# A change to a kernel

A Trainium2 kernel in raw Bass. Each change is traced through the code before it is run; then its result is given, and at the end why.

## The inputs

From the reference program:

~~~python
D_MODEL = 1024
BATCH = 1
SEQ = 1024
DEPTH = 1
DEC_BATCH = 8
DEC_SEQ = 1
PAST_LEN = 2048
PAGE_SIZE = 128
NSA_HEADS = 8
NSA_KV_HEADS = 2
NSA_GROUP = NSA_HEADS // NSA_KV_HEADS
HEAD_DIM = 64
ROPE_DIM = HEAD_DIM // 4
ROPE_THETA = 500000.0
CMP_BLOCK = 32
CMP_STRIDE = 16
SEL_BLOCK = 64
SEL_TOPN = 16
WINDOW = 512
Q_BLOCK = 128
FORCE_BONUS = 1000.0
N_NSA_ROWS = 4
DN_HEADS = 4
DN_HEAD_DIM = 128
DN_WIDTH = DN_HEADS * DN_HEAD_DIM
DN_CONV = 4
DN_CHUNK = 64
N_GROUPS = 4
EXPERTS_PER_GROUP = 8
N_EXPERTS = N_GROUPS * EXPERTS_PER_GROUP
TOP_K = 2
D_EXPERT = 512
MOE_BLOCK = 128
EPS = 1e-6
NSA_Q_COLS = NSA_HEADS * HEAD_DIM
NSA_KV_COLS = NSA_KV_HEADS * HEAD_DIM
SPLIT_SIZES = (NSA_Q_COLS,) + (NSA_KV_COLS,) * 6 + (NSA_HEADS * 3, 3 * DN_WIDTH, DN_HEADS, DN_HEADS, DN_WIDTH, D_MODEL, D_MODEL)
IN_COLS = sum(SPLIT_SIZES)
kernel_name = 'hybrid_nsa_gdn_hmoe_step'
~~~

The reference program's inputs, by name, type and shape:

~~~text
x_prompt: float32 [1, 1024, 1024]
x_sample: float32 [8, 1, 1024]
cache_nsa: float32 [1, 160, 128, 4, 2, 64]
page_table: int32 [8, 16]
state_win: float32 [1, 8, 512, 2, 2, 64]
state_dn_conv: float32 [1, 8, 3, 1536]
state_dn_S: float32 [1, 8, 4, 128, 128]
norm_mix: float32 [1, 1024]
w_in: float32 [1, 1024, 5408]
q_norm: float32 [1, 64]
k_norm: float32 [1, 3, 64]
cmp_pos: float32 [1, 2, 32, 64]
w_cmp: float32 [1, 2, 32, 64, 64]
dn_conv_w: float32 [1, 4, 1536]
dn_A_log: float32 [1, 4]
dn_dt_bias: float32 [1, 4]
dn_norm: float32 [1, 128]
w_proj_a: float32 [1, 512, 1024]
w_proj_b: float32 [1, 512, 1024]
w_out: float32 [1, 1024, 1024]
norm_ffn: float32 [1, 1024]
w_router_g: float32 [1, 1024, 4]
b_router_g: float32 [1, 4]
w_router_e: float32 [1, 1024, 32]
b_router_e: float32 [1, 32]
w_gate: float32 [1, 32, 1024, 512]
w_up: float32 [1, 32, 1024, 512]
w_down: float32 [1, 32, 512, 1024]
~~~

## The kernel

This version passes the check below. Parts that the changes do not touch are left out, as marked.

~~~python
from contextlib import ExitStack
import numpy as np
import concourse.bass as bass
from concourse import mybir
F32 = mybir.dt.float32
I32 = mybir.dt.int32
ALU = mybir.AluOpType
ACT = mybir.ActivationFunctionType
AX = mybir.AxisListType
P = 128
D = 1024
KD = D // P
# ... lines 13 to 31 left out
MAXBLK = 48
# ... lines 33 to 36 left out
def constants():
# ... lines 38 to 46 left out
    put("ident", np.eye(P))
# ... lines 48 to 82 left out
CONST, WHERE = constants()
# ... lines 84 to 128 left out
def block_norm(nc, L, PS, C, x_p, x_s, gain, hT):
    ctx = ExitStack()
    with ctx:
# ... lines 132 to 185 left out
        def _(pe):
            for t, n in enumerate(rows):
# ... lines 188 to 190 left out
                for k in range(KD):
                    ins = nc.tensor.transpose(PS[2 * (t % 2) + k // 4][:, (k % 4) * P:(k % 4) * P + n],
                                              xn[0:n, t % 2, k * P:(k + 1) * P], C["ident"][0:n, 0:n])
# ... lines 194 to 221 left out
        for c, (pieces, _) in enumerate(loads):
# ... lines 223 to 267 left out
        self.engine, self.semaphore, self.n = engine, semaphore, 0
# ... lines 269 to 272 left out
def block_conv(nc, L, PS, C, state_conv, conv_w, dnT, convT, out_conv_p, out_conv_s):
# ... lines 274 to 276 left out
    with ctx:
# ... lines 278 to 300 left out
        def _(pe):
            pe.wait_ge(rows_loaded, 32)
            for c in range(NC):
                ins = nc.tensor.transpose(PS[0][:, c * NR:(c + 1) * NR], rows[0:NR, c * P:(c + 1) * P], C["ident"][0:NR, 0:NR])
            ins.then_inc(rows_tp, 1)
            for c in range(NC):
                ins = nc.tensor.transpose(PS[1 + c // 4][0:3 + TS, (c % 4) * P:(c % 4 + 1) * P], dnT[:, c, TP - 3:TT], C["ident"][:, :])
# ... lines 308 to 360 left out
        def _(pool):
# ... lines 362 to 368 left out
            for u, (c, j, t0, n) in enumerate(units):
                if u >= 2:
                    pool.wait_ge(bcast_done, u - 1)
                if j < 2:
                    ins = nc.gpsimd.tensor_tensor(diag[:, u % 2], C["ident"].unsqueeze(1).to_broadcast([P, 4, P]),
                                                  rn[:, 32 * j + c:32 * j + 32:8].unsqueeze(2).to_broadcast([P, 4, P]), ALU.mult)
                else:
                    ins = nc.gpsimd.tensor_tensor(diag[0:TS, u % 2, 0, 0:TS], C["ident"][0:TS, 0:TS],
# ... lines 377 to 423 left out
def block_delta(nc, L, PS, C, dnT, ab, S_out):
    ctx = ExitStack()
    with ctx:
# ... lines 427 to 435 left out
        tg, D1, D2, Tm, Wb, wT, vnew, S, o, Bf = (t(n, H4) for n in ("tg", "D1", "D2", "T", "W", "wT", "vnew", "S", "o", "B_first"))
# ... lines 437 to 451 left out
        def _(pe):
# ... lines 453 to 459 left out
            def rows(c):
# ... lines 461 to 463 left out
                for h in heads:
                    nc.tensor.transpose(PS[0][:, hs[h]], dnT[:, 4 + h, tok(c)], C["ident"])
                for h in heads:
                    ins = nc.tensor.transpose(PS[1][:, hs[h]], dnT[:, 8 + h, tok(c)], C["ident"])
# ... lines 468 to 474 left out
            def queries_and_first(c):
# ... lines 476 to 480 left out
                for h in heads:
                    ins = nc.tensor.transpose(PS[3][:, hs[h]], Bf[:, h, :], C["ident"])
# ... lines 483 to 540 left out
        def _(pool):
# ... lines 542 to 549 left out
            def start(c):
# ... lines 551 to 559 left out
                nc.gpsimd.tensor_tensor(Tm[:, :, :], bc(C["ident"]), Bf[:, :, :], ALU.subtract).then_inc(t_init, 1)
# ... lines 561 to 571 left out
        def _(dve):
# ... lines 573 to 599 left out
            def first_and_queries(c):
                i = c % 2
                dve.wait_ge(first_tp, c + 1)
                nc.vector.scalar_tensor_tensor(Um[i][:, :, :], v4(PS[3]), -1.0, bc(C["ident"]), ALU.mult, ALU.add).then_inc(tu_done, 1)
# ... lines 604 to 681 left out
            sp.wait_ge(s_ready, NT + 1)
            sp.dma_start(S_out.rearrange("h d e -> d h e"), S[:, :, :]).then_inc(s_stored, 16)
            sp.wait_ge(s_stored, 16)
def block_delta_sample(nc, L, PS, C, state_S, dnT, ab_s, Os, S_out):
    ctx = ExitStack()
    with ctx:
        sem = L.signals.named("e_")
        S_loaded = sem("S_loaded")
        S_stored = [sem("S_stored0"), sem("S_stored1")]
        diag_done, row_done, row_ready, kS_done, v_ready, vdiag_done, vb_done, T1_done, S_ready, o_done, o_copied, otp_done, dve_step = map(
            sem, ("diag", "row", "row_ready", "kS", "v_ready", "vdiag", "vb", "T1", "S_ready", "o", "o_copied", "otp", "dve_step"))
        t = Region(L, A_OA, A_FREE + 14336)
        S0 = t("S0", [P, TS, DH, P])
        S1 = t("S1", [P, 2, DH, P])
        diag = t("diag", [P, 2, DH, P])
        T1 = t("T1", [P, DH, P])
        rdiag = t("rdiag", [TS, 2, DH, TS])
        row = t("row", [P, 2, DH, TS])
        bg = t("bg", [P, DH, TS])
        bv = t("bv", [P, DH, TS])
        kx = t("kx", [P, DH, TS])
        vn = t("vn", [P, DH, TS])
        oT = t("oT", [P, DH, TS])
        q, k, v = (dnT[:, 4 * i:4 * i + 4, TP:TT] for i in range(3))
        block = ctx.enter_context(nc.Block())
        @block.sync
        def _(sp):
            sp.dma_start(S0[:, 0:4], state_S[0:4].rearrange("b h d e -> d b h e")).then_inc(S_loaded, 16)
            sp.dma_start(S0[:, 4:8], state_S[4:8].rearrange("b h d e -> d b h e")).then_inc(S_loaded, 16)
            for b in range(TS):
                sp.wait_ge(S_ready, b + 1)
                sp.dma_start(S_out[b].rearrange("h d e -> d h e"), S1[:, b % 2]).then_inc(S_stored[b % 2], 16)
            for s in S_stored:
                sp.wait_ge(s, 16 * (TS // 2))
        @block.gpsimd
        def _(pool):
            for i in range(2):
                nc.gpsimd.tensor_tensor(rdiag[:, i], C["ident"][0:TS, 0:TS].unsqueeze(1).to_broadcast([TS, DH, TS]),
                                        ab_s[0:TS, 0, 4 * i:4 * i + 4].unsqueeze(2).to_broadcast([TS, DH, TS]), ALU.mult).then_inc(diag_done, 1)
            pool.wait_ge(v_ready, 1)
            for b in range(TS):
                if b >= 2:
                    pool.wait_ge(vb_done, b - 1)
                nc.gpsimd.tensor_tensor(diag[:, b % 2], C["ident"].unsqueeze(1).to_broadcast([P, DH, P]),
                                        vn[:, :, b].unsqueeze(2).to_broadcast([P, DH, P]), ALU.mult).then_inc(vdiag_done, 1)
        @block.tensor
        def _(pe):
            def read_state(b):
                pe.wait_ge(S_ready, b + 1)
                for h in range(DH):
                    ins = nc.tensor.matmul(PS[2][:, h * TS + b:h * TS + b + 1], S1[:, b % 2, h, :], q[:, h, b:b + 1], start=True, stop=True)
# ... lines 733 to 738 stand in the diff
                    ins = nc.tensor.matmul(PS[0][:, h * TS + b:h * TS + b + 1], S0[:, b, h, :], k[:, h, b:b + 1], start=True, stop=True)
            ins.then_inc(kS_done, 1)
            for b in range(TS):
                pe.wait_ge(vdiag_done, b + 1)
                if b >= 2:
                    pe.wait_ge(T1_done, b - 1)
                nc.tensor.matmul(PS[(1, 5)[b % 2]][:, :], C["ones"], diag[:, b % 2].rearrange("p h n -> p (h n)"), start=True, stop=True).then_inc(vb_done, 1)
                if b >= 1:
                    read_state(b - 1)
            read_state(TS - 1)
            pe.wait_ge(o_copied, 1)
            for h in range(DH):
                ins = nc.tensor.transpose(PS[4][0:TS, h * P:(h + 1) * P], oT[:, h, :], C["ident"])
            ins.then_inc(otp_done, 1)
        @block.scalar
        def _(act):
            act.wait_ge(row_done, 1)
            nc.scalar.activation(row[:, 0], PS[3][:, 0:32].rearrange("p (h b) -> p h b", h=DH), ACT.Exp).then_inc(row_ready, 1)
            nc.scalar.copy(row[:, 1], PS[3][:, 32:64].rearrange("p (h b) -> p h b", h=DH)).then_inc(row_ready, 1)
        @block.vector
        def _(dve):
            step = Steps(dve, dve_step)
            dve.wait_ge(row_ready, 2)
            nc.vector.tensor_tensor(bg[:, :, :], row[:, 0], row[:, 1], ALU.mult)
            step(nc.vector.tensor_tensor(bv[:, :, :], v, row[:, 1], ALU.mult))
            dve.wait_ge(kS_done, 1)
            step(nc.vector.tensor_tensor(kx[:, :, :], PS[0][:, 0:DH * TS].rearrange("p (h b) -> p h b", h=DH), bg[:, :, :], ALU.mult))
            nc.vector.tensor_tensor(vn[:, :, :], bv[:, :, :], kx[:, :, :], ALU.subtract).then_inc(v_ready, 1)
            for b in range(TS):
                if b >= 2:
                    dve.wait_ge(S_stored[b % 2], 16 * (b // 2))
                    dve.wait_ge(o_done, b - 1)
                nc.vector.tensor_tensor(S1[:, b % 2], S0[:, b], row[:, 0, :, b].unsqueeze(2).to_broadcast([P, DH, P]), ALU.mult)
                dve.wait_ge(vb_done, b + 1)
                if b:
                    dve.wait_ge(S_ready, b)
                nc.vector.tensor_tensor(T1[:, :, :], PS[(1, 5)[b % 2]][:, :].rearrange("p (h n) -> p h n", h=DH), k[:, :, b].unsqueeze(2).to_broadcast([P, DH, P]), ALU.mult).then_inc(T1_done, 1)
                dve.wait_ge(T1_done, b + 1)
                nc.vector.tensor_tensor(S1[:, b % 2], S1[:, b % 2], T1[:, :, :], ALU.add).then_inc(S_ready, 1)
            dve.wait_ge(o_done, TS)
            nc.vector.tensor_copy(oT[:, :, :], PS[2][:, 0:32].rearrange("p (h b) -> p h b", h=DH)).then_inc(o_copied, 1)
            dve.wait_ge(otp_done, 1)
            nc.vector.tensor_copy(Os[:, :], PS[4][0:TS, :])
def block_delta_gate(nc, L, PS, C, dnT, Os, R, Rs, dn_norm, obT):
    ctx = ExitStack()
    with ctx:
        sem = L.signals.named("h_")
        loaded, silu_done, zg_done, sq_done, ss_done, mean_done, r_done, y_done, tp_done, copied, dve_step = map(
            sem, ("loaded", "silu", "zg", "sq", "ss", "mean", "r", "y", "tp", "copied", "dve_step"))
        sq = L.at("h_sq", A_OA, [P, 2, DH, P])
# ... lines 789 to 836 left out
        def _(pe):
            for c, n, o, z in tiles:
# ... lines 839 to 841 left out
                for h in range(DH):
                    ins = nc.tensor.transpose(PS[c % 2][:, h * P:h * P + n], y[0:n, c % 2, h, :], C["ident"][0:n, 0:n])
                ins.then_inc(tp_done, 1)
GROUPS = ((Q0, 8, 0), (KS0, 2, 8), (KW0, 2, 10))
def block_qk(nc, L, PS, C, q_norm, k_norm, state_win, R, Rs, gates_p, gates_s, qT, kT, kv_p, kv_s, win_p, win_s):
    ctx = ExitStack()
    with ctx:
# ... lines 849 to 894 left out
            dve.wait_ge(loaded, 48)
            nc.vector.tensor_scalar(gain[:, 0, :], gain[:, 0, :], HD ** -0.5, None, ALU.mult).then_inc(gain_ready, 1)
            for c, n, x in cases:
                dve.wait_ge(sq_done, c + 1)
                nc.vector.tensor_reduce(ss[0:n, c, :], sq[0:n, c % 2], AX.X, ALU.add).then_inc(ss_done, 1)
            dve.wait_ge(ss_done, NT + 1)
            for n, a, b in spans:
                nc.vector.tensor_scalar(mean[0:n, a:b, :], ss[0:n, a:b, :], 1.0 / HD, EPS, ALU.mult, ALU.add).then_inc(mean_done, 1)
            dve.wait_ge(r_done, 2)
            for c, n, x in cases:
                for at, h, slot in GROUPS:
                    ins = nc.vector.tensor_tensor(heads(x, at, h), heads(x, at, h), r[0:n, c, slot:slot + h].unsqueeze(2).to_broadcast([n, h, HD]), ALU.mult)
                ins.then_inc(x_done, 1)
            dve.wait_ge(xg_done, NT + 1)
            for i, (at, h, slot) in enumerate(GROUPS):
                for n, t0, t1, x in ((P, 0, NT, R[:, :, at:at + h * HD]), (TS, NT, NT + 1, Rs[:, at:at + h * HD].unsqueeze(1))):
                    x = x.rearrange("p t (h d) -> p t h d", d=HD)
                    nt = t1 - t0
                    cos, sin = (C[k][0:n, ROT * t0:ROT * t1].rearrange("p (t d) -> p t d", d=ROT).unsqueeze(2).to_broadcast([n, nt, h, ROT]) for k in ("cos", "sin"))
                    a, b = x[:, :, :, 0:ROT], x[:, :, :, ROT:2 * ROT]
                    ra, rb, rc, rd = (t[0:n, 0:nt, 0:h, :] for t in rot)
                    nc.vector.tensor_tensor(ra, a, cos, ALU.mult)
                    nc.vector.tensor_tensor(rb, b, sin, ALU.mult)
                    nc.vector.tensor_tensor(rc, b, cos, ALU.mult)
                    step(nc.vector.tensor_tensor(rd, a, sin, ALU.mult))
                    nc.vector.tensor_tensor(a, ra, rb, ALU.subtract)
                    ins = nc.vector.tensor_tensor(b, rc, rd, ALU.add)
                    ins.then_inc(rope_done, 1)
                    dve.wait_ge(rope_done, 2 * i + (1 if t0 == 0 else 2))
            for c, n, x in cases:
                dve.wait_ge(tp_done, 2 * c + 2)
                nc.vector.tensor_copy(kT[:, :, c * P:c * P + n], PS[2 * (c % 2) + 1][:, :].rearrange("p (j n) -> p j n", j=4)[:, :, 0:n]).then_inc(dve_copied, 1)
        @block.tensor
        def _(pe):
            pe.wait_ge(rope_done, 6)
            for c, n, x in cases:
                if c >= 2:
                    pe.wait_ge(act_copied, c - 1)
                for j in range(4):
                    pair = x[:, j * P:(j + 1) * P]
                    ins = nc.tensor.transpose(PS[2 * (c % 2)][:, j * P:j * P + n], pair, C["ident"][0:n, 0:n])
                ins.then_inc(tp_done, 1)
                if c >= 2:
                    pe.wait_ge(dve_copied, c - 1)
                for j, at in enumerate((KS0, KW0, KC0, VC0)):
                    ins = nc.tensor.transpose(PS[2 * (c % 2) + 1][:, j * P:j * P + n], x[:, at:at + P], C["ident"][0:n, 0:n])
                ins.then_inc(tp_done, 1)
        @block.scalar
        def _(act):
            nc.scalar.activation(gates_p[:, :, :], R[:, :, NG0:RAB], ACT.Sigmoid)
            nc.scalar.activation(gates_s[:, :], Rs[:, NG0:RAB], ACT.Sigmoid)
# ... lines 946 to 951 stand in the diff
            for a in range(2):
                engine.dma_start(W[64 * t:64 * t + 64, i, :, a, :],
                                 w_cmp[i, 16 * a:16 * a + 16].rearrange("(q t) d e -> t d q e", t=2)[t]).then_inc(loaded, 16)
def block_compress_prompt(nc, L, PS, C, cmp_pos, w_cmp, kT, cpos, kv_cmp):
    ctx = ExitStack()
    with ctx:
        sem = L.signals.named("m_")
        pos_loaded, pos_tp, pos_copied, w_loaded, pair_loaded, half_done, x_copied, kv_done, c_done, c_copied, twin_ready = map(
            sem, ("pos_loaded", "pos_tp", "pos_copied", "w_loaded", "pair_loaded", "half", "x_copied", "kv", "c", "c_copied", "twin"))
        Wg = L.at("m_wg", A_MID, [P, 2, 16, 2, 64])
        W = L.at("m_w", A_OA, [P, 2, 8, 2, 64])
        T = Region(L, A_FREE, A_SMALL)
        pos = T("m_pos", [32, P])
        posT = T("m_posT", [P, 32])
        X = T("m_X", [P, 2, 2, 64])
        twin = T("m_twin", [P, 64])
        block = ctx.enter_context(nc.Block())
        @block.sync
        def _(sp):
            sp.dma_start(pos[:, :], cmp_pos.rearrange("i (q t) d -> (i q) (t d)", t=2)).then_inc(pos_loaded, 16)
            for i in range(2):
                for g in range(2):
                    for a in range(2):
                        sp.dma_start(Wg[64 * g:64 * g + 64, i, :, a, :], w_cmp[i, 16 * a:16 * a + 16].rearrange("l d e -> d l e")).then_inc(w_loaded, 16)
        @block.scalar
        def _(act):
            load_pair_weights(nc, act, w_cmp, W, pair_loaded)
            act.wait_ge(half_done, 1)
            v = PS[8].rearrange("p (b n) -> p b n", b=8)[:, 2:4, 0:128].rearrange("p g (i n) -> p g i n", i=2)
            nc.scalar.copy(X[64:P, :, :, 0:NCP], v[64:P, :, :, 1:NCP + 1]).then_inc(x_copied, 1)
        @block.tensor
# ... lines 983 to 988 stand in the diff
                    for g in range(2):
                        rows = slice(64 * g, 64 * g + 64)
                        ins = nc.tensor.matmul(PS[2 + g][:, 64 * i:64 * i + 64], Wg[rows, i, l, :, :].rearrange("p a e -> p (a e)"),
                                               kT[rows, 2 + i, l:l + 16 * NCP + 1:16], start=(l == 0), stop=(l == 15))
            ins.then_inc(half_done, 1)
            pe.wait_ge(pos_copied, 1)
            pe.wait_ge(pair_loaded, 128)
            for i in range(2):
                for q in range(16):
                    ins = nc.tensor.matmul(PS[1][:, 64 * i:64 * i + 64], posT[:, 16 * i + q:16 * i + q + 1].to_broadcast([P, P]), W[:, i, q % 8, q // 8, :],
                                           start=(q == 0), stop=(q == 15))
            ins.then_inc(c_done, 1)
            pe.wait_ge(x_copied, 2)
            pe.wait_ge(twin_ready, 1)
            for i in range(2):
                for g in range(2):
                    ins = nc.tensor.matmul(PS[4][0:NCP, P * i + 64 * g:P * i + 64 * g + 64], X[:, g, i, 0:NCP], twin[:, :], start=True, stop=True)
            ins.then_inc(kv_done, 1)
        @block.vector
        def _(dve):
            nc.vector.tensor_tensor(twin[:, :], C["ident"][:, 0:64], C["ident"][:, 64:P], ALU.add).then_inc(twin_ready, 1)
            dve.wait_ge(pos_tp, 1)
            nc.vector.tensor_copy(posT[:, :], PS[0][:, 0:32]).then_inc(pos_copied, 1)
            dve.wait_ge(half_done, 1)
            v = PS[8].rearrange("p (b n) -> p b n", b=8)[:, 2:4, 0:128].rearrange("p g (i n) -> p g i n", i=2)
            nc.vector.tensor_copy(X[0:64, :, :, 0:NCP], v[0:64, :, :, 0:NCP]).then_inc(x_copied, 1)
            dve.wait_ge(c_done, 1)
            for i in range(2):
                nc.vector.tensor_copy(cpos[:, i, :].rearrange("p (g e) -> p g e", g=2),
                                      PS[1][:, 64 * i:64 * i + 64].unsqueeze(1).to_broadcast([P, 2, 64])).then_inc(c_copied, 1)
            dve.wait_ge(c_copied, 2)
            dve.wait_ge(kv_done, 1)
            for i in range(2):
                nc.vector.tensor_tensor(kv_cmp[0:NCP, i, :], PS[4][0:NCP, P * i:P * i + P], cpos[0:NCP, i, :], ALU.add)
def block_cmp_norm(nc, L, PS, C, k_gain, n, B, kc, kcT, base, end, bank=0):
    ctx = ExitStack()
    with ctx:
        sem = L.signals.named(f"r{B}_")
        loaded, mean_done, r_done, k_ready, tp_done, copied, dve_step = map(sem, ("loaded", "mean", "r", "k_ready", "tp", "copied", "dve_step"))
        T = Region(L, base, end)
        gain = T("r_gain", [P, HD])
        sq = T("r_sq", [P, 2 * B, HD])
        mean, r = T("r_mean", [P, 2 * B]), T("r_r", [P, 2 * B])
        rot = [T(f"r_rot{i}", [P, 2 * B, ROT]) for i in range(4)]
        x = kc.rearrange("p b (g d) -> p (b g) d", d=HD)
        block = ctx.enter_context(nc.Block())
        @block.sync
        def _(sp):
            sp.dma_start(gain[:, :], k_gain.unsqueeze(0).to_broadcast([P, HD])).then_inc(loaded, 16)
        @block.gpsimd
        def _(pool):
            pool.wait_ge(mean_done, 1)
            nc.gpsimd.tensor_tensor(r[0:n, :], mean[0:n, :], C["mhalf"][0:n, 0:1].to_broadcast([n, 2 * B]), ALU.pow).then_inc(r_done, 1)
        @block.vector
        def _(dve):
            step = Steps(dve, dve_step)
            step(nc.vector.tensor_tensor(sq[0:n], x, x, ALU.mult))
            step(nc.vector.tensor_reduce(mean[0:n, :], sq[0:n], AX.X, ALU.add))
            nc.vector.tensor_scalar(mean[0:n, :], mean[0:n, :], 1.0 / HD, EPS, ALU.mult, ALU.add).then_inc(mean_done, 1)
            dve.wait_ge(r_done, 1)
            dve.wait_ge(loaded, 16)
            step(nc.vector.tensor_tensor(x, x, r[0:n, :].unsqueeze(2).to_broadcast([n, 2 * B, HD]), ALU.mult))
            step(nc.vector.tensor_tensor(x, x, gain[0:n, :].unsqueeze(1).to_broadcast([n, 2 * B, HD]), ALU.mult))
            cos, sin = (C[k][0:n, :].unsqueeze(1).to_broadcast([n, 2 * B, ROT]) for k in ("ccos", "csin"))
            a, b = x[:, :, 0:ROT], x[:, :, ROT:2 * ROT]
            ra, rb, rc, rd = (t[0:n] for t in rot)
            nc.vector.tensor_tensor(ra, a, cos, ALU.mult)
            nc.vector.tensor_tensor(rb, b, sin, ALU.mult)
            nc.vector.tensor_tensor(rc, b, cos, ALU.mult)
            step(nc.vector.tensor_tensor(rd, a, sin, ALU.mult))
            nc.vector.tensor_tensor(a, ra, rb, ALU.subtract)
            nc.vector.tensor_tensor(b, rc, rd, ALU.add).then_inc(k_ready, 1)
            for s in range(B):
                dve.wait_ge(tp_done, s + 1)
# ... lines 1063 to 1068 stand in the diff
                    pe.wait_ge(copied, s - 1)
                nc.tensor.transpose(PS[bank + s % 2][:, 0:n], kc[:, s, :], C["ident"][0:n, 0:n]).then_inc(tp_done, 1)
def block_attend_prompt(nc, L, PS, C, qT, kT, kcT, kv_cmp, R, gates, oaT):
    NWT = WIN // P
    SEL, WINB, CMP, PW = 0, TP, TP + (NWT + 1) * P, TP + (NWT + 1) * P + 64
    RING = 5
    ctx = ExitStack()
    with ctx:
        sem = L.signals.named("a_")
        sel_s, win_s, sel_max, win_max, sel_exp, win_exp, sel_scaled, win_scaled, tp_done, act_pt, dve_pt, pv_done, o_ready, o_copied, dve_step = map(
            sem, ("sel_s", "win_s", "sel_max", "win_max", "sel_exp", "win_exp", "sel_scaled", "win_scaled",
                  "tp", "act_pt", "dve_pt", "pv", "o_ready", "o_copied", "dve_step"))
        T = Region(L, A_MID - 2 * TT * 4, A_OA)
        T2 = Region(L, A_FREE, A_SMALL)
        Pb = [T("a_P0", [P, 2, PW]), T2("a_P1", [P, 2, PW])]
        PT = [T(f"a_PT{n}", [P, 4 * P]) for n in range(RING)]
        small = T2("a_small", [P, 2, 4, 6])
        units = [(i, j) for i in range(NT) for j in range(4)]
        def window(i):
            return max(0, i - NWT)
        def halves(i):
            sel = [(g, SEL + k * P, P, 0, k) for k in range(i + 1) for g in range(2)]
            lo = window(i)
            win = [(g, WINB + (k - lo) * P, P, 1, k) for k in range(lo, i + 1) for g in range(2)]
            win += [(g, CMP, NCP, 2, 0) for g in range(2)]
            return [[b[n:n + 4] for n in range(0, len(b), 4)] for b in (sel, win)]
        S = PS[8].rearrange("p (s n) -> p s n", s=4)[:, 0:2, :]
        first_quad, win_quad = [], []
        n = 0
        for i, j in units:
            a, b = halves(i)
            first_quad.append(n)
            win_quad.append(n + len(a))
            n += len(a) + len(b)
        first_quad.append(n)
        block = ctx.enter_context(nc.Block())
        @block.tensor
        def _(pe):
            def keys(u, branch, first, done):
                i, j = units[u]
                width = (i + 1 - first) * P
                for c0 in range(0, width, 512):
                    w = min(512, width - c0)
                    masks = []
                    if c0 + w == width:
                        masks.append((w - P, "causal"))
                    if branch == 1 and i - first == NWT and c0 == 0:
                        masks.append((0, "edge"))
                    for g in range(2):
                        rows = slice(64 * g, 64 * g + 64)
                        ins = nc.tensor.matmul(S[:, g, c0:c0 + w], qT[rows, j, i * P:(i + 1) * P],
                                               kT[rows, branch, first * P + c0:first * P + c0 + w], start=True, stop=not masks)
                    for g in range(2):
                        for m, (at, name) in enumerate(masks):
                            ins = nc.tensor.matmul(S[:, g, c0 + at:c0 + at + P], C["ident"], C[name], start=False, stop=(m == len(masks) - 1))
# ... lines 1124 to 1129 left out
            def win_scores(u):
# ... lines 1131 to 1136 left out
                for g in range(2):
                    ins = nc.tensor.matmul(S[:, g, 640:640 + NCP], C["ident"], C["cmpmask"][:, 64 * i:64 * i + NCP], start=False, stop=True)
                ins.then_inc(win_s, 1)
            def turn(f, quad, u):
                if f >= 2:
                    pe.wait_ge((act_pt, dve_pt)[f % 2], (f - 2) // 2 + 1)
                for k, (g, at, keys, _, _) in enumerate(quad):
                    ins = nc.tensor.transpose(PS[4 + f % 2][0:keys, k * P:(k + 1) * P], Pb[u % 2][:, g, at:at + keys], C["ident"])
# ... lines 1145 to 1294 left out
def block_window_keys(nc, L, PS, C, state_win, page_table, qT, kT, gates_s, qbd, snew, g64, pages, sw):
    ctx = ExitStack()
    with ctx:
# ... lines 1298 to 1319 left out
        def _(pe):
            pe.wait_ge(loaded, 16 * TS)
            for b in range(TS):
                if b >= 4:
                    pe.wait_ge((act_copied, dve_copied)[b % 2], (b - 4) // 2 + 1)
                for t in range(WIN // P):
                    ins = nc.tensor.transpose(PS[b % 4][:, t * P:(t + 1) * P], kw[:, b, t, :], C["ident"])
# ... lines 1327 to 1349 left out
def block_cache_keys(nc, L, PS, C, cache, pages, w_cmp, cpos, qbd, kcs, vcs):
    HP = NPAGE // 2
    ctx = ExitStack()
    with ctx:
# ... lines 1354 to 1419 left out
        def _(pe):
            def turn(b, n):
# ... lines 1422 to 1428 left out
                for k in range(4):
                    ins = nc.tensor.transpose(PS[4 + n % 2][:, k * P:(k + 1) * P], stage[s % 3][:, 4 * (q % 2) + k, q // 2, :], C["ident"])
# ... lines 1431 to 1472 left out
        def _(dve):
            nc.vector.tensor_tensor(twin[:, :], C["ident"][:, 0:64], C["ident"][:, 64:P], ALU.add).then_inc(twin_ready, 1)
            copies(dve, 1, dve_copied)
def block_attend_sample(nc, L, PS, C, cache, pages, state_win, kcsT, vcs, qbd, snew, g64, sw, Rs, oaT):
    ctx = ExitStack()
    with ctx:
        sem = L.signals.named("b_")
        v_loaded, pool_v_loaded, vw_loaded = sem("v_loaded"), sem("pool_v_loaded"), sem("vw_loaded")
        c_done, grouped, g_copied, imp_done, ct_done, ct_copied, pd_done, pd_copied, pt_done, act_pt, dve_pt, o_done = map(
            sem, ("c", "grouped", "g_copied", "imp", "ct", "ct_copied", "pd", "pd_copied", "pt", "act_pt", "dve_pt", "o"))
        max_done, exp_done, p_ready, pg_ready, dve_step, pd_ready, o_copied, otp_done = map(
            sem, ("max", "exp", "p_ready", "pg_ready", "dve_step", "pd_ready", "o_copied", "otp"))
        X = Region(L, A_R, A_RS)
        v_lo = X("b_vlo", [P, 4, NPAGE, P])
        ss = X("b_ss", [64, PAST + 1])
        PT = X("b_PT", [P, NPAGE, 64])
        wT = X("b_wT", [P, WIN // P, 64])
        pc, pcg, pgT, pcT = X("b_pc", [64, P]), X("b_pcg", [64, P]), X("b_pgT", [P, 64]), X("b_pcT", [P, 64])
        score, top, msk = X("b_score", [64, 3, 40]), X("b_top", [64, 2, 8]), X("b_msk", [64, 40])
        st, pdd, pd = X("b_st", [64, 16]), X("b_pdd", [64, 2, 64]), X("b_pd", [TS, 2, 64])
        v_hi = L.at("b_vhi", A_DN, [P, 4, NPAGE, P])
        vw_lo = L.at("b_vwlo", A_DN + 32768, [P, TS - 1, WIN // P, P])
        vw_hi = X("b_vwhi", [P, 1, WIN // P, P])
        osb = X("b_o", [NH, TS, P])
        NW = WIN // P
        block = ctx.enter_context(nc.Block())
        def load_values(queue, b, loaded):
            v = v_lo[:, b] if b < 4 else v_hi[:, b - 4]
            for p in range(NPAGE):
                page = queue.value_load(pages[0:1, NPAGE * b + p:NPAGE * b + p + 1], min_val=0, max_val=cache.shape[0] - 1)
                queue.dma_start(v[:, p, :], cache[bass.ds(page, 1), :, 3 * P:4 * P].rearrange("a t c -> (a t) c")).then_inc(loaded, 16)
        @block.sync
        def _(sp):
            for b in range(4):
                load_values(sp, b, v_loaded)
            for b in range(TS):
                dst = vw_lo[:, b] if b < TS - 1 else vw_hi[:, 0]
                sp.dma_start(dst, state_win[b, :, P:2 * P].rearrange("(t p) c -> p t c", p=P)).then_inc(vw_loaded, 16)
        @block.gpsimd
        def _(pool):
            for b in (4, 5):
                load_values(pool, b, pool_v_loaded)
        @block.tensor
        def _(pe):
            for b in range(TS):
                ins = nc.tensor.matmul(PS[6][0:64, 0:NCS], qbd[:, b, :], kcsT[:, b, 0:NCS], start=(b == 0), stop=(b == TS - 1))
            ins.then_inc(c_done, 1)
            pe.wait_ge(p_ready, 1)
            nc.tensor.matmul(PS[5][0:NCS, 0:64], pc[:, 0:NCS], C["group"][0:64, :], start=True, stop=True).then_inc(grouped, 1)
            pe.wait_ge(pg_ready, 1)
# ... lines 1523 to 1528 stand in the diff
                    k = 8 * h + t
                    ins = nc.tensor.transpose(PS[4 + h][:, t * 64:(t + 1) * 64], ss[:, k * P:(k + 1) * P], C["ident"][0:64, 0:64])
                ins.then_inc(pt_done, 1)
            for t in range(NW):
                ins = nc.tensor.transpose(PS[0][:, t * 64:(t + 1) * 64], sw[:, t * P:(t + 1) * P], C["ident"][0:64, 0:64])
            ins.then_inc(pt_done, 1)
            nc.tensor.matmul(PS[6][0:TS, 0:P], C["seq"][0:64, :], pdd[:, :, :].rearrange("r i c -> r (i c)"), start=True, stop=True).then_inc(pd_done, 1)
            pe.wait_ge(pd_copied, 1)
            pe.wait_ge(ct_copied, 1)
            pe.wait_ge(act_pt, 1)
            pe.wait_ge(dve_pt, 2)
            pe.wait_ge(vw_loaded, 16 * TS)
            pe.wait_ge(v_loaded, 16 * 6 * NPAGE)
            pe.wait_ge(pool_v_loaded, 16 * 2 * NPAGE)
            for b in range(TS):
                cols = slice(8 * b, 8 * b + 8)
                o = PS[1 + b // 4][0:NH, P * (b % 4):P * (b % 4) + P]
                v = v_lo[:, b] if b < 4 else v_hi[:, b - 4]
                w = vw_lo[:, b] if b < TS - 1 else vw_hi[:, 0]
                nc.tensor.matmul(o, pd[:, 0, cols], Rs[:, VS0:VS0 + P], start=True, stop=False)
                nc.tensor.matmul(o, pd[:, 1, cols], Rs[:, VW0:VW0 + P], start=False, stop=False)
                for t in range(NPAGE):
                    nc.tensor.matmul(o, PT[:, t, cols], v[:, t, :], start=False, stop=False)
                for t in range(NW):
                    nc.tensor.matmul(o, wT[:, t, cols], w[:, t, :], start=False, stop=False)
                ins = nc.tensor.matmul(o, pcT[0:NCS, cols], vcs[0:NCS, b, :], start=False, stop=True)
                if b % 4 == 3:
                    ins.then_inc(o_done, 1)
            pe.wait_ge(o_copied, 2)
            for b in range(TS):
                ins = nc.tensor.transpose(PS[3][:, 8 * b:8 * b + 8], osb[:, b, :], C["ident"][0:NH, 0:NH])
            ins.then_inc(otp_done, 1)
        @block.scalar
        def _(act):
            for b in (6, 7):
                load_values(act, b, v_loaded)
            act.wait_ge(max_done, 1)
            nc.scalar.activation(pc[:, 0:NCS], PS[6][0:64, 0:NCS], ACT.Exp, bias=st[:, 0:1], accum_out=st[:, 1:2]).then_inc(exp_done, 1)
            act.wait_ge(grouped, 1)
            nc.scalar.copy(pgT[0:NCS, :], PS[5][0:NCS, 0:64]).then_inc(g_copied, 1)
            act.wait_ge(ct_done, 1)
            nc.scalar.copy(pcT[0:NCS, :], PS[7][0:NCS, 0:64]).then_inc(ct_copied, 1)
            act.wait_ge(max_done, 2)
            nc.scalar.activation(sw[:, 1:WIN + 1], sw[:, 1:WIN + 1], ACT.Exp, bias=st[:, 4:5], accum_out=st[:, 6:7]).then_inc(exp_done, 1)
            act.wait_ge(max_done, 3)
            nc.scalar.activation(ss[:, :], ss[:, :], ACT.Exp, bias=st[:, 3:4], accum_out=st[:, 5:6]).then_inc(exp_done, 1)
            act.wait_ge(pt_done, 1)
            nc.scalar.copy(PT[:, 0:8, :], PS[4][:, :].rearrange("p (t r) -> p t r", r=64)).then_inc(act_pt, 1)
        @block.vector
        def _(dve):
# ... lines 1579 to 1604 left out
            nc.vector.tensor_scalar(pdd[:, 0, :], C["ident"][0:64, 0:64], ss[:, PAST:PAST + 1], None, ALU.mult).then_inc(pd_ready, 1)
            nc.vector.tensor_scalar(pdd[:, 1, :], C["ident"][0:64, 0:64], sw[:, WIN:WIN + 1], None, ALU.mult).then_inc(pd_ready, 1)
# ... lines 1607 to 1681 left out
def block_out(nc, L, PS, C, x_p, x_s, w_out, norm_ffn, w_rg, w_re, b_rg, b_re, mixed, x1, h2_rows, logits):
    ctx = ExitStack()
    with ctx:
# ... lines 1685 to 1729 left out
        def _(pe):
# ... lines 1731 to 1739 left out
            for t, n in tiles:
# ... lines 1741 to 1745 left out
                for k in range(KD):
                    ins = nc.tensor.transpose(PS[4 + k // 4][:, (k % 4) * P:(k % 4) * P + n], h2[0:n, t % 2, k * P:(k + 1) * P], C["ident"][0:n, 0:n])
# ... lines 1748 to 1816 left out
def block_route(nc, L, PS, C, logits, slot, weight, blocks, table, weights):
# ... lines 1818 to 1820 left out
    with ctx:
# ... lines 1822 to 1834 left out
        before = Y("t_before", [P, NT1 + 1, NE])
# ... lines 1836 to 1926 left out
        def _(pool):
            pool.wait_ge(fill_ready, 3)
            pool.dma_start(table.rearrange("(p b) c -> p b c", p=P), fill[:, :, :]).then_inc(filled, 16)
            pool.wait_ge(filled, 16)
            pool.wait_ge(slot_ready, 1)
            for t, n in TILES:
                for k in range(2):
                    pool.indirect_dma_start(out=table, out_offset=bass.IndirectOffsetOnAxis(ap=slot[0:n, t, k:k + 1], axis=0),
                                            in_=tok[0:n, t, k, :], in_offset=None).then_inc(scattered, 16)
            pool.wait_ge(scattered, 16 * 2 * NT1)
def block_experts(nc, L, PS, C, weights, h2_rows, table, blocks, expert_out):
    ctx = ExitStack()
    with ctx:
# ... lines 1940 to 1957 left out
        def each_block(engine, first=None, tail=None, rest=None):
# ... lines 1959 to 1975 left out
        def _(sp):
# ... lines 1977 to 1979 left out
            sp.dma_start(raw[:, :, :], table.rearrange("(b p) c -> b p c", p=P)).then_inc(slots_loaded, 16)
# ... lines 1981 to 2021 left out
        def _(pe):
            def transpose_rows(par, u):
                pe.wait_ge(x_loaded[par], 16 * u)
                for k in range(KD):
                    ins = nc.tensor.transpose(PS[k // 4][:, (k % 4) * P:(k % 4 + 1) * P], x[par][:, k * P:(k + 1) * P], C["ident"])
                ins.then_inc(tp_done[par], 1)
            def gate_and_up(par, u, u_next, b):
# ... lines 2029 to 2031 left out
                for w, bank in ((wg, 2), (wu, 3)):
                    for k in range(KD):
                        ins = nc.tensor.matmul(PS[bank][:, :], xT[par][:, k, :], w[par][:, k, :], start=(k == 0), stop=(k == KD - 1))
# ... lines 2035 to 2044 left out
            def transposes(par, u, u_next):
                transpose_rows(1 - par, u_next)
                pe.wait_ge(a_done[par], u)
                for k in range(4):
                    ins = nc.tensor.transpose(PS[4][:, k * P:(k + 1) * P], a[:, k * P:(k + 1) * P], C["ident"])
                ins.then_inc(atp_done[par], 1)
            pe.wait_ge(slots_float, 1)
            for c in range(2):
                ins = nc.tensor.transpose(PS[7][:, 64 * c:64 * c + NB], rawf[:, c, :], C["ident"][0:NB, 0:NB])
# ... lines 2054 to 2080 left out
                dve.wait_ge(down_done[par], u + 1)
                nc.vector.tensor_copy(out[par][:, 512:1024], PS[6][:, :]).then_inc(out_dve[par], 1)
            def copies(par, u, u_next):
                copy_rows(1 - par, u_next)
                dve.wait_ge(atp_done[par], u)
                nc.vector.tensor_copy(aT[:, :, :], PS[4][:, :].rearrange("p (k n) -> p k n", k=4)).then_inc(aT_done[par], 1)
            dve.wait_ge(slots_loaded, 16)
            nc.vector.tensor_copy(rawf[:, :, :], raw[:, :, :].rearrange("b p c -> b c p")).then_inc(slots_float, 1)
            dve.wait_ge(slots_tp, 1)
            for c in range(2):
                nc.vector.tensor_copy(tokens[:, :, c], PS[7][:, 64 * c:64 * c + NB]).then_inc(slots_ready, 1)
            copy_rows(0, 1)
            each_block(dve, times_up, copy_out, copies)
def block_combine(nc, L, C, weight, x1, expert_out, y_p, y_s):
    ctx = ExitStack()
    with ctx:
        sem = L.signals.named("z_")
        got = [sem(f"got{i}") for i in range(3)]
        stored = [sem("stored0"), sem("stored1")]
        y_done, step_sem = sem("y_done"), sem("step")
        T = Region(L, A_HT, A_CONST)
        r = [T(f"z_r{i}", [P, 2, D]) for i in range(3)]
        tiles = [(t, P) for t in range(NT)] + [(NT, TS)]
        rows = expert_out[0:2 * TT].rearrange("(k t) n -> t k n", k=2)
        block = ctx.enter_context(nc.Block())
        @block.scalar
        def _(act):
            for t, n in tiles:
                if t >= 3:
                    act.wait_ge(y_done, t - 2)
                act.dma_start(r[t % 3][0:n, :, :], rows[t * P:t * P + n]).then_inc(got[t % 3], 16)
        @block.vector
        def _(dve):
            step = Steps(dve, step_sem)
            for t, n in tiles:
                dve.wait_ge(got[t % 3], 16 * (t // 3 + 1))
                x = x1[0:n, t, :]
                step(nc.vector.scalar_tensor_tensor(x, r[t % 3][0:n, 0, :], weight[0:n, t, 0:1], x, ALU.mult, ALU.add))
                nc.vector.scalar_tensor_tensor(x, r[t % 3][0:n, 1, :], weight[0:n, t, 1:2], x, ALU.mult, ALU.add).then_inc(y_done, 1)
        @block.sync
        def _(sp):
            for t, n in tiles:
                sp.wait_ge(y_done, t + 1)
                dst = y_p[0, t * P:(t + 1) * P, :] if t < NT else y_s[:, 0, :]
                sp.dma_start(dst, x1[0:n, t, :]).then_inc(stored[t % 2], 16)
            sp.wait_ge(stored[0], 16 * 5)
            sp.wait_ge(stored[1], 16 * 4)
def load_constants(nc, L, table):
    t = L.at("constants", A_CONST, [P, CONST.shape[1]])
    with nc.semaphore("constants_loaded") as loaded, nc.Block() as block:
        @block.sync
# ... lines 2132 to 2138 stand in the diff
    PS = [whole[:, 512 * i:512 * i + 512] for i in range(8)] + [whole[:, :]]
    C = load_constants(nc, L, I["shape_constants"])
    hT = L.at("hT", A_HT, [P, KD, TT])
    R = L.at("R", A_R, [P, NT, RW])
    Rs = L.at("Rs", A_RS, [TS, RW])
    block_norm(nc, L, PS, C, I["x_prompt"], I["x_sample"], I["norm_mix"][0], hT)
    dnT = L.at("dnT", A_DN, [P, 12, TT])
    block_project(nc, L, PS, C, I["w_in"][0], hT, R, Rs, dnT)
    obT = L.at("obT", A_OB, [P, DH, TT])
    convT = L.at("convT", A_FREE + 18432, [P, 12, 4 + 3 * TS])
    ab_p = L.at("ab_p", A_END - 512, [P, NT, 8])
    ab_s = L.at("ab_s", A_END - 256, [TS, 1, 8])
    Os = L.at("Os", A_FREE + 14336, [TS, DW])
    block_conv(nc, L, PS, C, I["state_dn_conv"][0], I["dn_conv_w"][0], dnT, convT, O["conv_prompt"][0, 0], O["conv_sample"][0])
    block_decays(nc, L, PS, C, I["dn_A_log"][0], I["dn_dt_bias"][0], R, Rs, ab_p, ab_s)
    block_delta(nc, L, PS, C, dnT, ab_p, O["S_prompt"][0, 0])
    block_delta_sample(nc, L, PS, C, I["state_dn_S"][0], dnT, ab_s, Os, O["S_sample"][0])
    block_delta_gate(nc, L, PS, C, dnT, Os, R, Rs, I["dn_norm"][0], obT)
    L.signals.renew()
    S = Region(L, A_SMALL, A_END)
    gates_p, gates_s = S("gates_p", [P, NT, 24]), S("gates_s", [TS, 24])
    cpos, kv_cmp, kcT = S("cpos", [P, 2, P]), S("kv_cmp", [64, 2, P]), S("kcT", [P, 1, 64])
    qT, kT = L.at("qT", A_QT, [P, 4, TT]), L.at("kT", A_KT, [P, 4, TT])
    oaT = L.at("oaT", A_OA, [P, 4, TT])
    rows = lambda ap: ap.rearrange("b t i g d -> b t (i g d)")
    block_qk(nc, L, PS, C, I["q_norm"][0], I["k_norm"][0], rows(I["state_win"][0]), R, Rs, gates_p, gates_s, qT, kT,
             rows(O["kv_prompt"][0])[0], rows(O["kv_sample"][0])[:, 0], rows(O["win_prompt"][0])[0], rows(O["win_sample"][0]))
    block_compress_prompt(nc, L, PS, C, I["cmp_pos"][0], I["w_cmp"][0], kT, cpos, kv_cmp)
    block_cmp_norm(nc, L, PS, C, I["k_norm"][0, 2], NCP, 1, kv_cmp[0:NCP, 0:1, :], kcT, A_FREE, A_SMALL)
    block_attend_prompt(nc, L, PS, C, qT, kT, kcT, kv_cmp, R, gates_p, oaT)
    L.signals.renew()
    Z = Region(L, A_FREE, A_SMALL)
    kcs, vcs, kcsT, qbd = Z("kcs", [P, TS, P]), Z("vcs", [P, TS, P]), Z("kcsT", [P, TS, P]), Z("qbd", [P, TS, 64])
    snew, g64 = Z("snew", [64, 2]), Z("g64", [64, 3])
    pages = Z("pages", [1, TS * NPAGE], I32)
    sw = L.at("sw", A_OA - 2080, [64, WIN + 1])
    block_window_keys(nc, L, PS, C, rows(I["state_win"][0]), I["page_table"], qT, kT, gates_s, qbd, snew, g64, pages, sw)
    cache = I["cache_nsa"][0].rearrange("n t i g d -> n t (i g d)")
    block_cache_keys(nc, L, PS, C, cache, pages, I["w_cmp"][0], cpos, qbd, kcs, vcs)
    block_cmp_norm(nc, L, PS, C, I["k_norm"][0, 2], NCS, TS, kcs[0:NCS, :, :], kcsT, A_R, A_RS, 4)
    block_attend_sample(nc, L, PS, C, cache, pages, rows(I["state_win"][0]), kcsT, vcs, qbd, snew, g64, sw, Rs, oaT)
    L.signals.renew()
    lo, hi = L.at("mixed_lo", A_R + 41856, [P, 4, TT]), L.at("mixed_hi", A_FREE, [P, 4, TT])
    mixed = [(lo, hi)[m // 4][:, m % 4, :] for m in range(KD)]
    block_merge(nc, L, PS, C, I["w_in"][0], I["w_proj_a"][0], I["w_proj_b"][0], hT, oaT, obT, mixed)
    K = Region(L, A_OB, A_R)
    logits, slot, weight, blocks = K("logits", [P, NT + 1, NG + NE]), K("slot", [P, NT + 1, 2], I32), K("weight", [P, NT + 1, 2]), K("blocks", [1, 64], I32)
    x1 = L.at("x1", A_R, [P, NT + 1, D])
    h2_rows = nc.dram_tensor("h2_rows", [TT + 1, D], F32, kind="Internal").ap()
    table = nc.dram_tensor("slot_tokens", [(MAXBLK + 2) * P, 2], I32, kind="Internal").ap()
    expert_out = nc.dram_tensor("expert_out", [2 * TT + 1, D], F32, kind="Internal").ap()
# ... lines 2190 to 2192 left out
    block_route(nc, L, PS, C, logits, slot, weight, blocks, table, weights)
    block_experts(nc, L, PS, C, weights, h2_rows, table, blocks, expert_out)
# ... lines 2195 to 2203 left out
def kernel(**inputs):
# ... lines 2205 to 2209 left out
    ins = {n: nc.dram_tensor(n, a.shape, mybir.dt.from_np(a.dtype), kind="ExternalInput").ap() for n, a in arrays.items()}
# ... lines 2211 to 2214 left out
~~~

## The check

Each version is built for the chip and then run in the instruction-level simulator with its race detector on. The run must end, and the outputs must be finite and agree with the reference within bounds. A version can fail by a data race, a semaphore race, a deadlock, NaN or inf, wrong values, a read of memory that it has not written, or a refusal by the build. The simulator fills memory that was never written with NaN and refuses most reads of bytes that still belong to an earlier tile.

## Change 1, to the kernel above

~~~diff
--- before.py
+++ after.py
@@ -733,6 +733,7 @@
                 ins.then_inc(o_done, 1)
             pe.wait_ge(diag_done, 2)
             nc.tensor.matmul(PS[3][:, 0:64], C["ones"][0:TS, :], rdiag[:, :, :, :].rearrange("p i h b -> p (i h b)"), start=True, stop=True).then_inc(row_done, 1)
+            wake(nc, C, PS[7], 6)
             pe.wait_ge(S_loaded, 32)
             for b in range(TS):
                 for h in range(DH):
@@ -946,6 +947,9 @@
             for c, n, x in cases:
                 act.wait_ge(tp_done, 2 * c + 1)
                 nc.scalar.copy(qT[:, :, c * P:c * P + n], PS[2 * (c % 2)][:, :].rearrange("p (j n) -> p j n", j=4)[:, :, 0:n]).then_inc(act_copied, 1)
+def wake(nc, C, bank, n):
+    for _ in range(n):
+        nc.tensor.matmul(bank[:, :], C["ident"], C["wide"], start=True, stop=True)
 def load_pair_weights(nc, engine, w_cmp, W, loaded):
     for i in range(2):
         for t in range(2):
@@ -983,6 +987,7 @@
         def _(pe):
             pe.wait_ge(pos_loaded, 16)
             nc.tensor.transpose(PS[0][:, 0:32], pos[:, :], C["ident"][0:32, 0:32]).then_inc(pos_tp, 1)
+            wake(nc, C, PS[7], 6)
             pe.wait_ge(w_loaded, 128)
             for i in range(2):
                 for l in range(16):
@@ -1063,6 +1068,7 @@
                 nc.vector.tensor_copy(kcT[:, s, 0:n], PS[bank + s % 2][:, 0:n]).then_inc(copied, 1)
         @block.tensor
         def _(pe):
+            wake(nc, C, PS[7], 4)
             pe.wait_ge(k_ready, 1)
             for s in range(B):
                 if s >= 2:
@@ -1523,6 +1529,7 @@
             nc.tensor.transpose(PS[7][0:NCS, 0:64], pcg[:, 0:NCS], C["ident"][0:64, 0:64]).then_inc(ct_done, 1)
             pe.wait_ge(g_copied, 1)
             nc.tensor.matmul(PS[6][0:64, 0:NSEL], pgT[0:NCS, :], C["ovl"][0:NCS, :], start=True, stop=True).then_inc(imp_done, 1)
+            wake(nc, C, PS[4], 6)
             pe.wait_ge(pd_ready, 2)
             for h in range(2):
                 for t in range(8):
@@ -2132,7 +2139,9 @@
         def _(sp):
             sp.dma_start(t[:, :], table).then_inc(loaded, 16)
             sp.wait_ge(loaded, 16)
-    return {name: t[:, a:a + n] for name, (a, n) in WHERE.items()}
+    table = {name: t[:, a:a + n] for name, (a, n) in WHERE.items()}
+    table["wide"] = t[:, 0:4 * P]
+    return table
 def build(nc, I, O):
     L = Layout(nc)
     whole = nc.alloc_psum_tensor("psum", [P, 4096], F32)
~~~

### Trace

1. The hunks in order.
   - `block_delta_sample`, PE: six matmuls into `PS[7][:, :]`, after the `row_done` matmul and before `pe.wait_ge(S_loaded, 32)`.
   - A new module function `wake(nc, C, bank, n)`: `lhsT = C["ident"]`, `rhs = C["wide"]`, `start=True, stop=True`, no semaphore.
   - `block_compress_prompt`, PE: six into `PS[7]`, after `pos_tp`.
   - `block_cmp_norm`, PE: four into `PS[7]` at the head. It is called with bank 0 and with bank 4.
   - `block_attend_sample`, PE: six into `PS[4]`, between `imp_done` and `pe.wait_ge(pd_ready, 2)`.
   - `load_constants`: the dict gains `wide = t[:, 0:512]`, and the name `table` is rebound.

2. Does rebinding `table` break the load? The closure runs `sp.dma_start(t[:, :], table)`. A nested function reads the variable when it is called, which happens at the latest when the `with` statement ends. The rebinding stands after that statement, so the DMA still sees the DRAM argument.

3. Operand legality. `ident` is [128,128] and `wide` is [128,512], both F32 in SBUF. The output `whole[:, 3584:4096]` is [128,512] fp32, 2048 bytes, exactly one bank. For `PS[4]` it is columns 2048 to 2559, also one bank. The Trainium skill's PSUM page allows one bank per matmul, up to 512 fp32 columns.

4. Are 512 columns there and written? `t` has `CONST.shape[1]` columns, filled by one whole-tile DMA with a wait for 16. The body of `constants()` is left out, but `cmpmask` alone is sliced as `64 * i : 64 * i + NCP` for i up to 7, so it spans about 511 columns, and `ident` adds 128. The width exceeds 512. `block_combine` ends its region at `A_CONST`, and nothing printed writes over the table.

5. Could 0 times a mask entry make NaN? The passing code multiplies `C["ident"]` by `C["causal"]` and `C["cmpmask"]`; an infinite entry there would already give NaN off the diagonal. The other tables (ident, ones, cos and so on) are finite by their use. Moreover no printed line reads the wake result.

6. `block_delta_sample`, bank 7. Its PE outputs are `PS[3]`, `PS[0]`, `PS[(1, 5)[b % 2]]`, `PS[2]` and `PS[4]`. ACT reads bank 3; DVE reads 0, 1, 5, 2, 4. For b = 0, 1, 7 the ring gives banks 1, 5, 5. Bank 7 has no other user in the block. During the wakes ACT may read bank 3, a different bank.

7. Could a reader from the preceding block still be on bank 7? In the existing code, `block_compress_prompt` writes `PS[0]` after only `pos_loaded`, while the last `block_qk` copies of banks 0 to 3 are not waited for by any PE line there. That is ordered only if the end of an `nc.Block` joins the engines, and `block_attend_sample` opens PE with no wait at all. The join covers bank 7 as well.

8. `block_compress_prompt`, bank 7. PE writes 0, 2, 3, 1, 4. The `PS[8]` view takes `[:, 2:4, 0:128]`, banks 2 and 3. DVE may copy bank 0 during the wakes. No overlap.

9. `block_cmp_norm`. With bank=0 the transposes use bank 0 (B is 1); with bank=4 they use 4 and 5 for s = 0..7. The second call raises a question: does PSUM carry data across it? Banks 0 to 3 could hold cache scores, since `ss` is filled in the left-out DVE part. Bank 7 is then overwritten in the next block by `PS[7][0:NCS, 0:64]`. A value kept in bank 7 and read in the left-out DVE lines before `pg_ready` cannot be excluded from print, but nothing printed suggests one.

10. `block_attend_sample`, bank 4. When the wakes start, ACT may still be copying bank 7 to `pcT` and DVE may read bank 6 after `imp_done`; bank 5 has been copied (`g_copied`). Bank 4 was last used by `block_cmp_norm`, whose copies finished before the join. Its next writer is PE: h = 0, t = 0..7 at columns 64t up to 511, and ACT reads only after `pt_done` 1. The Trainium skill's PSUM page states that matmuls start and complete in program order, so every wake lands before the transposes' increment. Both use rows starting at partition 0, so there is no second row tile at another offset. The transposes overwrite all 512 columns, so no wake value survives in what `PT` copies.

11. Accumulation bits. Each wake clears and sets only its own bank. No group is open in 7 or 4: the attend output groups live in banks 1 and 2 and start later. The experts' slot transposes, a later use of bank 7, overwrite.

12. Semaphores. No count changes; each increment stays on its original instruction, and no wake waits, so no cycle can form.

13. The riskiest access is the wake into `PS[4]`, closed by in-order PE writes and `act.wait_ge(pt_done, 1)`. Bank 7 in the second `block_cmp_norm` keeps a small doubt from unseen lines. The forecast is that the version passes.

Verdict before the run: it passes the check (chance of passing: 93 in 100).

### Result

The version passed the check. It also gave the right result on a Trainium2 chip.

## Why change 1 passed

A near version failed with a data race:

~~~text
PsumBankConflict: PSUM bank conflict (core 0): PE WRITE(psum) and the earlier Activation READ(psum) both use PSUM bank 7, partitions 0-31, and nothing orders them: the earlier instruction is Activation instruction #763 and engine PE is only synchronized with Activation instructions through #762.
Prior Instruction I-14515 : ACT TensorCopy wait:S[b_ct]>=1 out=[dt.float32@b_pcT_144_12192_set:[[64, 127], [1, 64]]] in=[dt.float32@psum_set+3584:[[4096, 127], [1, 64]]]  update:S[b_ct_copied]++1
[cut]
~~~

From that version to this one:

~~~diff
--- before.py
+++ after.py
@@ -1530,5 +1530,5 @@
             pe.wait_ge(g_copied, 1)
             nc.tensor.matmul(PS[6][0:64, 0:NSEL], pgT[0:NCS, :], C["ovl"][0:NCS, :], start=True, stop=True).then_inc(imp_done, 1)
-            wake(nc, C, PS[7], 6)
+            wake(nc, C, PS[4], 6)
             pe.wait_ge(pd_ready, 2)
             for h in range(2):
~~~

The easiest break is in `block_attend_sample`. Before the wakes, PE has waited for `g_copied`, the ACT copy out of bank 5. The following ACT instruction, `nc.scalar.copy(pcT[0:NCS, :], PS[7][0:NCS, 0:64])`, signals `ct_copied`, for which PE waits only after the transposes. That read may therefore still run beside the wakes.

The near version has `wake(nc, C, PS[7], 6)` there, and its message names this pair: ACT read #763 of bank 7, updating `b_ct_copied`, with PE synchronized only through #762.

`wake(nc, C, PS[4], 6)` avoids the bank in use. In the printed lines, bank 4 next receives PE transposes, which land after the wakes because matmuls complete in program order. ACT reads it only after `act.wait_ge(pt_done, 1)`, and the transposes have by then replaced all 512 columns. The PSUM page sets the deciding rule: two engines must not use one bank and quadrant at the same time, whatever the addresses. The other wakes use bank 7, which no other printed line of their blocks touches.

The trace in hindsight. The forecast was right. Step 10 decided it: it saw that "ACT may still be copying bank 7 to `pcT`" and that bank 4 has no reader until `pt_done`. The near version's message confirms the first half.



Step 7 rested on the end of `nc.Block` joining the engines, inferred from existing code. Step 9 left open whether left-out DVE lines read an older value from bank 7, and step 4 inferred the table width from slices. The pass settles these for the checker. The correct result on the chip agrees.

To carry over. When dummy matmuls are added to keep PE busy, compare their target bank with every read by ACT or DVE that PE has not yet waited for; a wait for one ACT copy does not cover the following ACT copy.
